# A change to a kernel

A Trainium2 kernel in raw Bass. Each change is traced through the code before it is run; then its result is given, and at the end why.

## The inputs

From the reference program:

~~~python
D_MODEL = 1024
BATCH = 1
SEQ = 1024
DEPTH = 2
DEC_BATCH = 1
DEC_SEQ = 32
PAST_LEN = 256
CHUNK = 64
N_EVEN = (DEPTH + 1) // 2
N_ODD = DEPTH // 2
EPS = 1e-6
A_CHUNK = 128
A_GROUPS = 4
A_WIDTH = D_MODEL
A_GROUP_DIM = A_WIDTH // A_GROUPS
B_HEAD_DIM = 64
B_WIDTH = D_MODEL
B_HEADS = B_WIDTH // B_HEAD_DIM
B_GROUPS = 2
B_STATE = 128
B_CONV = 4
B_CONV_DIM = B_WIDTH + 2 * B_GROUPS * B_STATE
SSD_BLOCK = 128
C_HEADS = 8
C_HEAD_DIM = D_MODEL // C_HEADS
C_WIDTH = C_HEADS * C_HEAD_DIM
Q_BLOCK = 128
EVEN_IN = 3 * A_WIDTH + B_WIDTH + B_CONV_DIM + B_HEADS
EVEN_SPLITS = (A_WIDTH, 2 * A_WIDTH, 3 * A_WIDTH, 3 * A_WIDTH + B_WIDTH, 3 * A_WIDTH + B_WIDTH + B_CONV_DIM)
ODD_IN = 4 * C_WIDTH + C_HEADS
ODD_SPLITS = (C_WIDTH, 2 * C_WIDTH, 3 * C_WIDTH, 4 * C_WIDTH)
kernel_name = "hybrid_stream_gmlp_ssd_fox_step"
~~~

The reference program's inputs, by name, type and shape:

~~~text
x_prompt: float32 [1, 1024, 1024]
x_sample: float32 [1, 32, 1024]
cache_fox_k: float32 [1, 1, 256, 8, 128]
cache_fox_v: float32 [1, 1, 256, 8, 128]
cache_fox_logf: float32 [1, 1, 256, 8]
state_ssd: float32 [1, 1, 16, 64, 128]
state_conv: float32 [1, 1, 3, 1536]
norm_pre: float32 [2, 1024]
norm_post: float32 [2, 1024]
w_in_even: float32 [1, 1024, 5648]
w_out_even: float32 [1, 2048, 1024]
gmlp_ws: float32 [1, 4, 128, 128]
gmlp_bs: float32 [1, 4, 128]
gmlp_gv: float32 [1, 4, 256]
ssd_conv_w: float32 [1, 1536, 4]
ssd_conv_b: float32 [1, 1536]
ssd_dt_bias: float32 [1, 16]
ssd_a_log: float32 [1, 16]
ssd_d: float32 [1, 16]
ssd_norm_g: float32 [1, 1024]
w_in_odd: float32 [1, 1024, 4104]
fox_b_forget: float32 [1, 8]
w_out_odd: float32 [1, 1024, 1024]
fox_gq: float32 [1, 128]
fox_gk: float32 [1, 128]
~~~

## The kernel

This version passes the check below. Parts that the changes do not touch are left out, as marked.

~~~python
import concourse.bass as bass
from concourse import mybir
from contextlib import ExitStack, contextmanager
f32 = mybir.dt.float32
f32r = mybir.dt.float32r
ALU = mybir.AluOpType
ACT = mybir.ActivationFunctionType
AX = mybir.AxisListType
P = 128
D = 1024
KT = D // P
SEQ, DEC = 1024, 32
TOK = SEQ + DEC
NB = SEQ // P
CH = TOK // 3
PAST = 256
EPS = 1e-6
EVEN_IN, XBC0, DT0 = 5648, 4096, 5632
XBC_TILES = 12
HEADS_B, GROUPS_B, HP = 16, 2, 64
A_GROUPS = 4
HEADS_C = 8
SCALE = float(P) ** -0.5
TAPS = 4
PADW = 3 + SEQ + 3 + DEC
CONVW = PADW - 3
SAMP = 3 + SEQ + 3
KEYS = SEQ + PAST + DEC
NEG = -30000.0
NEGBIG = -1e30
W_BC, W_DT, W_XZ, W_V, W_UZ, W_OE, W_F, W_QKVZ, W_OO, W_END = 0, 4, 5, 21, 29, 45, 61, 62, 94, 102
PRE0, POST0, PRE1, POST1, GSSD, CONVB, GQ, GK, CTX = 0, 8, 16, 24, 32, 40, 52, 53, 54
N_ROWS = CTX + 36
QUADS = [(0, 4, P), (4, 4, P), (8, 1, DEC)]
def tile_no(first, per, t):
    return first, per, t
def times(w, k, add):
    first, per, t = w
    return first * k + add + per * k * t
def loads_of_slot(w):
    first, per, t = w
    if per == 1:
        assert isinstance(t, int)
        first, t = first + t, 0
    return 16 * (first // 2 + 1) + 16 * (per // 2) * t
def slot(w):
    first, per, t = w
    return (first + (t if per == 1 else 0)) % 2
class Order:
    def __init__(self, eng, sem):
        self.eng, self.sem, self.base, self.n = eng, sem, 0, 0
    def __call__(self, ins):
        ins.then_inc(self.sem, 1)
        self.n += 1
        return ins
    def fence(self):
        self.eng.wait_ge(self.sem, self.base + self.n)
    @contextmanager
    def loop(self, start, end, per):
        before = self.base + self.n
        with self.eng.Fori(start, end) as t:
            self.base, self.n = before - per * start + per * t, 0
            yield t
            assert self.n == per, f"the loop's body counts {self.n}, not {per}"
        self.base, self.n = before + per * (end - start), 0
def hybrid_trunk(nc, x_prompt, x_sample, cache_k, cache_v, cache_logf, state_ssd, state_conv,
                 norm_pre, norm_post, w_in_even, w_out_even, gmlp_ws, gmlp_bs, gmlp_gv,
                 conv_w, conv_b, dt_bias, a_log, ssd_d, ssd_norm_g,
                 w_in_odd, b_forget, w_out_odd, gq, gk,
                 y_prompt, y_sample, k_prompt, v_prompt, logf_prompt, ssd_prompt, conv_prompt,
                 k_sample, v_sample, logf_sample, ssd_sample, conv_sample, gv_sample):
    ctx = ExitStack()
    ctx.enter_context(nc.allow_non_contiguous_dma(reason="small parameter vectors"))
    sems = {}
    def S(name):
        if name not in sems:
            sems[name] = ctx.enter_context(nc.semaphore(name))
        return sems[name]
    base = (nc.sbuf_base + 63) // 64 * 64
    end = nc.sbuf_usable_end
    BIG = KT * TOK * 4
# ... lines 82 to 84 left out
    A_W = A_R5 + BIG
    A_C = A_W + 6 * 4096
    def at(name, offset, shape, dt=f32):
        size = 4
        for s in shape[1:]:
            size *= s
        assert base + offset + size <= end, (name, base + offset + size - end)
        return nc.alloc_sbuf_tensor_at(name, shape, dt, offset=base + offset)
    class Region:
        def __init__(self, offset, limit):
            self.at, self.limit = offset, limit
        def __call__(self, name, shape, dt=f32):
            t = at(name, self.at, shape, dt)
            size = 4
            for s in shape[1:]:
                size *= s
            self.at += (size + 31) // 32 * 32
            assert self.at <= self.limit, (name, self.at - self.limit)
            return t
    HH = at("HH", A_H, [P, KT, TOK], f32r)
    HL = at("HL", A_H + BIG, [P, KT, TOK], f32r)
    HX = at("HX", A_H + BIG, [P, KT, TOK])
    WRAW = at("WRAW", A_W, [P, 2, KT, P])
    WH = at("WH", A_W + 8192, [P, 2, KT, P], f32r)
    WL = at("WL", A_W + 16384, [P, 2, KT, P], f32r)
    const = Region(A_C, end - base)
    IDENT = const("IDENT", [P, P])
    ONES = const("ONES", [P, P])
    COLS = const("COLS", [P, N_ROWS])
    CONVW_SB = const("CONVW", [P, XBC_TILES, TAPS])
    DCOL = const("DCOL", [P, 8])
    small = const("small", [P, 64])
    SS, MS, RT, RR = small[:, 0:9], small[:, 9:18], small[:, 18:27], small[:, 27:36]
    DTB, AL, EAL, BF = small[:, 36:37], small[:, 37:38], small[:, 38:39], small[:, 39:40]
    MX, MXR, NBIAS, RSUM, RINV = small[:, 40:44], small[:, 44:45], small[:, 45:46], small[:, 46:47], small[:, 47:48]
    c_phase = const.at
    XS = at("XS", A_R3, [P, NB + 1, D])
    r = Region(A_R4, A_W)
    SQJ = r("SQJ", [P, D])
    ROWS = r("ROWS", [P, P])
    DEXP = r("DEXP", [8, 2, HP])
    DSM = r("DSM", [8, 2])
    r = Region(A_R3, A_R5)
    CT = r("CT", [P, 2, TOK])
    BTOK = r("BTOK", [P, 2, 9, P])
    CBT = r("CBT", [P, 2, 9, P])
    m_at = r.at
    M = r("M", [P, 2, 9, P])
    BT = at("BT", m_at, [P, 2, TOK])
    ACSROW = r("ACSROW", [HEADS_B, TOK])
    XR = r("XR", [P, PADW])
    ACC = r("ACC", [P, CONVW])
    rows_at = r.at
    XC = r("XC", [P, TOK])
    XD = r("XD", [P, 9, P])
    XW = r("XW", [P, 9, P])
    YT = XW
    ST = r("ST", [P, 9, P])
    rows_end = r.at
    r = Region(c_phase, end - base)
    MASKT = r("MASKT", [P, P])
    CST = r("CST", [P, 6, XBC_TILES])
    SEL = r("SEL", [HEADS_B, 2, P])
    DECB = r("DECB", [P, HEADS_B, 9])
    DECR = r("DECR", [HEADS_B, HEADS_B, 9])
    TOKQ = r("TOKQ", [P, 4, 9, HEADS_B])
    FS = r("FS", [P, 2, P])
    FSO = r("FSO", [P, 2, P])
    SI = r("SI", [P, P])
    ZS = r("ZS", [P, TOK])
    CSO = r("CSO", [6 * XBC_TILES, P])
    r = Region(rows_at, rows_end)
    RW = [r(f"DTROW{i}", [HEADS_B, TOK]) for i in range(4)]
    r = Region(A_R5, A_W)
    RW += [r(f"DTROW{i}", [HEADS_B, TOK]) for i in range(4, 8)]
    YB = at("YB", A_R5, [P, 8, TOK])
    V = at("V", A_R3, [P, 8, 9 * P])
    YA = at("YA", A_R3, [P, 8, 9 * P])
    r = Region(A_R4, A_R5)
    VG = r("VG", [P, TOK])
    GVB = r("GVB", [P, A_GROUPS, 2 * P])
    vs_at = r.at
    SQV = r("SQV", [P, 9, 2 * P])
    VS = at("VS", vs_at, [P, 9, P])
    WS = r("WS", [P, A_GROUPS, P])
    WT = r("WT", [P, A_GROUPS, P])
    BSB = r("BSB", [P, A_GROUPS, P])
    UG = r("UG", [P, TOK])
    ZG = r("ZG", [P, TOK])
    r = Region(c_phase, end - base)
    TMP = r("TMP", [P, TOK])
    RSY = r("RSY", [P, 2, TOK])
    GSM = r("GSM", [P, 4, 16])
    YAH = at("YAH", A_R4, [P, 8, TOK], f32r)
    YAL = at("YAL", A_R5, [P, 8, TOK], f32r)
    O0 = at("O0", A_R3, [P, 8, TOK])
    XS2 = at("XS2", A_R4, [P, NB + 1, D])
    RSO = RSY[:, 0, :]
    SQA = RSY[:, 1, :]
    O1 = at("O1", A_R5, [P, 8, TOK])
    YO = at("YO", A_R4, [P, 2, 9, P])
    Y1 = at("Y1", A_R5, [P, 8, TOK])
    r = Region(A_R4, A_R5)
    QT = r("QT", [P, TOK])
    KALL = r("KALL", [P, KEYS])
    VTOK = r("VTOK", [P, 11, P])
    NFB = r("NFB", [P, KEYS])
    KTOK = at("KTOK", r.at - 4 * KEYS, [P, 9, P])
    SB = r("SB", [P, SEQ])
    PT = r("PT", [P, NB, P])
    ZSB = r("ZSB", [P, TOK])
    r = Region(A_R4, A_R5)
    FW = [r(f"FROW{i}", [HEADS_C, TOK]) for i in range(6)]
    r = Region(A_R5, A_W)
    LROW = r("LROW", [HEADS_C, KEYS])
    ONEROW = r("ONEROW", [HEADS_C, KEYS])
    LT = r("LT", [P, 9, HEADS_C])
    CLT = r("CLT", [P, 2, HEADS_C])
    r = Region(c_phase, end - base)
    TMPQ = r("TMPQ", [P, TOK])
    NFROW = r("NFROW", [HEADS_C, KEYS])
    SEL8 = r("SEL8", [HEADS_C, P])
    MASKD = r("MASKD", [P, P])
    KC = r("KC", [P, 2, P])
    PB = [ctx.enter_context(nc.psum_tensor(f"PB{i}", [P, 512], f32)) for i in range(8)]
    w_even = w_in_even[0].rearrange("(k p) e -> p k e", p=P)
    w_oe = w_out_even[0].rearrange("(s k p) e -> s p k e", s=2, p=P)
    w_odd = w_in_odd[0].rearrange("(k p) e -> p k e", p=P)
    w_oo = w_out_odd[0].rearrange("(k p) e -> p k e", p=P)
# ... lines 214 to 217 left out
    def _(sp):
        def load_w(w, src, cols=P):
            if not isinstance(w[2], int) or w[0] + w[1] * w[2] >= 2:
                sp.wait_ge(S("w_low"), times(w, 1, -1))
            sp.dma_start(WRAW[:, slot(w), :, 0:cols], src).then_inc(S(f"w_raw{slot(w)}"), 16)
        def even(col, n=P):
            return w_even[:, :, bass.ds(col, n)]
        for i, (src, rows) in enumerate([
                (norm_pre[0].rearrange("(k p) -> k p", p=P), (PRE0, 8)),
                (norm_post[0].rearrange("(k p) -> k p", p=P), (POST0, 8)),
                (norm_pre[1].rearrange("(k p) -> k p", p=P), (PRE1, 8)),
                (norm_post[1].rearrange("(k p) -> k p", p=P), (POST1, 8)),
                (ssd_norm_g[0].rearrange("(k p) -> k p", p=P), (GSSD, 8)),
                (conv_b[0].rearrange("(k p) -> k p", p=P), (CONVB, XBC_TILES)),
                (gq[0:1, :], (GQ, 1)), (gk[0:1, :], (GK, 1)),
                (state_conv[0, 0].rearrange("r (k p) -> (r k) p", p=P), (CTX, 36))]):
            sp.dma_start(ROWS[rows[0]:rows[0] + rows[1], :], src).then_inc(S("rows_in"), 16)
        sp.dma_start(DSM[:, :], ssd_d[0].rearrange("(t j) -> t j", j=2)).then_inc(S("rows_in"), 16)
        for b in range(NB):
            sp.dma_start(XS[:, b, :], xp[:, b, :]).then_inc(S(f"x_in{b}"), 16)
            if b == 1:
                load_w(tile_no(W_BC, 1, 0), even(XBC0 + 8 * P))
        sp.dma_start(XS[0:DEC, NB, :], x_sample[0]).then_inc(S(f"x_in{NB}"), 16)
        sp.dma_start(CONVW_SB[:, :, :], conv_w[0].rearrange("(t p) k -> p t k", p=P)).then_inc(S("par_in"), 16)
        sp.dma_start(DTB[0:HEADS_B, :], dt_bias[0].unsqueeze(1)).then_inc(S("par_in"), 16)
        sp.dma_start(AL[0:HEADS_B, :], a_log[0].unsqueeze(1)).then_inc(S("par_in"), 16)
        sp.dma_start(BF[0:HEADS_C, :], b_forget[0].unsqueeze(1)).then_inc(S("par_in"), 16)
        for j in range(1, 4):
            load_w(tile_no(W_BC, 1, j), even(XBC0 + (8 + j) * P))
        load_w(tile_no(W_DT, 1, 0), even(DT0, HEADS_B), HEADS_B)
        def states_out(t):
            sp.wait_ge(S("fs_out"), t + 1)
            for j, dst in enumerate((ssd_prompt, ssd_sample)):
                sp.dma_start(dst[0, 0].rearrange("(t h) p n -> t (h p) n", h=2)[t], FSO[:, j, :]) \
                    .then_inc(S("ssd_stored"), 16)
        def pair_loads(t):
            load_w(tile_no(W_XZ, 2, t), even(XBC0 + P * t))
            load_w(tile_no(W_XZ + 1, 2, t), even(3 * D + P * t))
            if not isinstance(t, int) or t > 0:
                sp.wait_ge(S("si_used"), t)
            sp.dma_start(SI[:, :], state_ssd[0, 0].rearrange("(t h) p n -> t (h p) n", h=2)[t]) \
                .then_inc(S("si_in"), 16)
        pair_loads(0)
        with sp.Fori(1, 8) as t:
            pair_loads(t)
            states_out(t - 1)
        load_w(tile_no(W_V, 1, 0), even(D))
        load_w(tile_no(W_V, 1, 1), even(D + P))
        states_out(7)
        sp.wait_ge(S("cso"), 1)
        for j, dst in enumerate((conv_prompt, conv_sample)):
            for q in range(3):
                sp.dma_start(dst[0, 0, q].rearrange("(t p) -> t p", p=P),
                             CSO[(3 * j + q) * XBC_TILES:(3 * j + q + 1) * XBC_TILES, :]).then_inc(S("conv_stored"), 16)
        sp.wait_ge(S("yb"), 8)
        sp.wait_ge(S("y_turn"), 24)
        sp.dma_start(GVB[:, :, :].rearrange("p g k -> p (g k)"),
                     gmlp_gv[0:1].rearrange("a g k -> a (g k)").broadcast_to([P, D])).then_inc(S("gv_in"), 16)
        sp.dma_start(BSB[:, :, :].rearrange("p g k -> p (g k)"),
                     gmlp_bs[0:1].rearrange("a g k -> a (g k)").broadcast_to([P, A_GROUPS * P])).then_inc(S("gv_in"), 16)
        sp.dma_start(WS[:, :, :], gmlp_ws[0].rearrange("g i j -> i g j")).then_inc(S("gv_in"), 16)
        with sp.Fori(1, 4) as i:
            for j in range(2):
                load_w(tile_no(W_V + j, 2, i), even(D + P * j + 2 * P * i))
        load_w(tile_no(W_UZ, 1, 0), even(0))
        load_w(tile_no(W_UZ, 1, 1), even(2 * D))
        sp.wait_ge(S("v_normed"), 4)
        sp.dma_start(gv_sample[0, 0].rearrange("t (k f) -> t k f", f=P), V[0:DEC, :, NB * P:]) \
            .then_inc(S("gv_stored"), 16)
        with sp.Fori(1, 8) as t:
            load_w(tile_no(W_UZ, 2, t), even(P * t))
            load_w(tile_no(W_UZ + 1, 2, t), even(2 * D + P * t))
        with sp.Fori(0, 8) as n:
            load_w(tile_no(W_OE, 2, n), w_oe[1][:, :, bass.ds(P * n, P)])
            load_w(tile_no(W_OE + 1, 2, n), w_oe[0][:, :, bass.ds(P * n, P)])
        def qkvz(h, j):
            load_w(tile_no(W_QKVZ + j, 4, h), w_odd[:, :, bass.ds(D * j + P * h, P)])
        load_w(tile_no(W_F, 1, 0), w_odd[:, :, 4 * D:4 * D + HEADS_C], HEADS_C)
        qkvz(0, 0)
        sp.wait_ge(S("p_chunk"), 3 * W_F)
        for b in range(NB):
            sp.dma_start(XS2[:, b, :], xp[:, b, :]).then_inc(S(f"x_in{b}"), 16)
        sp.dma_start(XS2[0:DEC, NB, :], x_sample[0]).then_inc(S(f"x_in{NB}"), 16)
        sp.wait_ge(S("x_turn"), 8)
        sp.dma_start(CLT[:, :, :], cache_logf[0, 0].rearrange("(b p) h -> p b h", p=P)).then_inc(S("clf_in"), 16)
        qkvz(0, 1)
        sp.wait_ge(S("lt"), 1)
        sp.dma_start(logf_prompt[0, 0].rearrange("(b p) h -> p b h", p=P), LT[:, 0:NB, :]).then_inc(S("lf_stored"), 16)
        sp.dma_start(logf_sample[0, 0], LT[0:DEC, NB, :]).then_inc(S("lf_stored"), 16)
        def out_odd_w(i, j):
            load_w(tile_no(W_OO + j, 2, i), w_oo[:, :, bass.ds(P * j + 2 * P * i, P)])
        def head(h, last=False):
            qkvz(h, 2)
            if isinstance(h, int) and h == 0:
                sp.wait_ge(S("lt"), 1)
            else:
                sp.wait_ge(S("y_read"), 9 * h)
                sp.wait_ge(S("v_stored"), 32 * h)
            sp.dma_start(KC[:, :, :], cache_k[0, 0].rearrange("(b p) h d -> p b h d", p=P)[:, :, h, :]) \
                .then_inc(S("kc_in"), 16)
            sp.dma_start(VTOK[:, NB:NB + 2, :], cache_v[0, 0].rearrange("(b p) h d -> p b h d", p=P)[:, :, h, :]) \
                .then_inc(S("vc_in"), 16)
            qkvz(h, 3)
            for j in range(2):
                out_odd_w(0, j) if last else qkvz(h + 1, j)
            sp.wait_ge(S("vt_read"), 3 * h + 3)
            sp.dma_start(v_prompt[0, 0].rearrange("(b p) h d -> p b h d", p=P)[:, :, h, :], VTOK[:, 0:NB, :]) \
                .then_inc(S("v_stored"), 16)
            sp.dma_start(v_sample[0, 0][:, h, :], VTOK[0:DEC, NB + 2, :]).then_inc(S("v_stored"), 16)
            sp.wait_ge(S("k_tok"), 3 * h + 3)
            sp.dma_start(k_prompt[0, 0].rearrange("(b p) h d -> p b h d", p=P)[:, :, h, :], KTOK[:, 0:NB, :]) \
                .then_inc(S("k_stored"), 16)
            sp.dma_start(k_sample[0, 0][:, h, :], KTOK[0:DEC, NB, :]).then_inc(S("k_stored"), 16)
        head(0)
        with sp.Fori(1, 7) as h:
            head(h)
        head(7, last=True)
        with sp.Fori(1, 4) as i:
            for j in range(2):
                out_odd_w(i, j)
        for k in range(8):
            sp.wait_ge(S("y_tok"), 3 * k + 3)
            sp.dma_start(yp[:, :, k * P:(k + 1) * P], YO[:, k % 2, 0:NB, :]).then_inc(S(f"y_stored{k % 2}"), 16)
            sp.dma_start(y_sample[0][:, k * P:(k + 1) * P], YO[0:DEC, k % 2, NB, :]).then_inc(S(f"y_stored{k % 2}"), 16)
        for name, n in (("ssd_stored", 16), ("conv_stored", 6), ("gv_stored", 1), ("lf_stored", 2),
                        ("k_stored", 16), ("v_stored", 16), ("y_stored0", 8), ("y_stored1", 8)):
            sp.wait_ge(S(name), 16 * n)
    @block.gpsimd
    def _(pool):
        order = Order(pool, S("pool_order"))
        def split_low(w):
            pool.wait_ge(S("w_high"), times(w, 1, 1))
            if not isinstance(w[2], int) or w[0] + w[1] * w[2] >= 2:
                pool.wait_ge(S("p_chunk"), times(w, 3, -3))
            pool.tensor_tensor(WL[:, slot(w), :, :], WRAW[:, slot(w), :, :], WH[:, slot(w), :, :].bitcast(f32),
                               ALU.subtract).then_inc(S("w_low"), 1)
        def split_lows(ws):
            for w in ws:
                split_low(w)
        order(pool.memset(IDENT[:, :], 0.0))
        order.fence()
        order(pool.affine_select(out=IDENT[:, :], in_=IDENT[:, :], compare_op=ALU.not_equal, fill=1.0, base=0,
                                 pattern=[[-1, P]], channel_multiplier=1))
        order(pool.memset(MASKT[:, :], 0.0))
        order.fence()
        pool.affine_select(out=MASKT[:, :], in_=MASKT[:, :], compare_op=ALU.is_ge, fill=NEG, base=0,
                           pattern=[[1, P]], channel_multiplier=-1).then_inc(S("masks"), 1)
        for w in range(W_XZ):
            split_low(tile_no(w, 1, 0))
        with pool.Fori(0, 8) as t:
            split_lows([tile_no(W_XZ + j, 2, t) for j in range(2)])
        with pool.Fori(0, 4) as i:
            split_lows([tile_no(W_V + j, 2, i) for j in range(2)])
        with pool.Fori(0, 8) as t:
            split_lows([tile_no(W_UZ + j, 2, t) for j in range(2)])
        with pool.Fori(0, 8) as n:
            split_lows([tile_no(W_OE + j, 2, n) for j in range(2)])
        split_low(tile_no(W_F, 1, 0))
        pool.wait_ge(S("h1_lo"), 8)
        order(pool.memset(MASKD[:, :], 0.0))
        order.fence()
        pool.affine_select(out=MASKD[:, :], in_=MASKD[:, :], compare_op=ALU.is_ge, fill=NEGBIG, base=0,
                           pattern=[[-1, P]], channel_multiplier=1).then_inc(S("masks"), 1)
        with pool.Fori(0, 8) as h:
            split_lows([tile_no(W_QKVZ + j, 4, h) for j in range(4)])
        with pool.Fori(0, 4) as i:
            split_lows([tile_no(W_OO + j, 2, i) for j in range(2)])
    def sample_rows(b):
        return DEC if b == NB else P
    def span(b, n=1):
        return slice(b * P, b * P + (DEC if b == NB else n * P))
    def groups_before(b):
        return b if b < 4 else (4 + 2 * (b - 4) if b < NB else 12)
    @block.tensor
    def _(pe):
        def mm(out, lhsT, rhs, start=True, stop=True):
            return pe.matmul(out, lhsT, rhs, start=start, stop=stop)
        def turn(out, in_):
            n = in_.shape[0]
            return pe.transpose(out, in_, IDENT[0:n, 0:n])
        def key_wait(rows):
            if rows <= DEC:
                pe.wait_ge(S("masks"), 1)
        def project(w, u, hi, lo, start=True, stop=True, ready=None):
# ... lines 402 to 420 left out
        for q, (b0, nb, rows) in enumerate(QUADS):
# ... lines 422 to 449 left out
        for i, row in enumerate((RW[0], RW[2], RW[3], ACSROW)):
# ... lines 451 to 456 left out
        def pair_front(g, t):
# ... lines 458 to 468 left out
            def decay_rows(n):
                j, q = ((0, 0), (0, 1), (1, 0), (1, 1), (0, 2), (1, 2))[n]
                if n >= 2:
                    pe.wait_ge(S("seg"), 6 * t + n - 1)
                b0, nb, rows = QUADS[q]
                width = nb * rows
                mm(PB[6 + n % 2][:, 0:width], SEL[:, j, :], ACSROW[:, b0 * P:b0 * P + width]).then_inc(S("bc"), 1)
            decay_rows(0)
            decay_rows(1)
            for q, (b0, nb, rows) in enumerate(QUADS):
# ... lines 479 to 482 left out
                for j in range(nb):
                    last = mm(PB[3 + q][:, j * P:(j + 1) * P], BTOK[0:rows, g, b0 + j, :], XW[0:rows, b0 + j, :])
                last.then_inc(S("ds"), 1)
            for n in range(2, 6):
                decay_rows(n)
# ... lines 488 to 524 left out
        with pe.Fori(0, 4) as i:
# ... lines 526 to 530 left out
            for j, src in enumerate((VG, UG)):
                pe.wait_ge(S("c_read2"), times(vt[j], 1, 1))
                for q, (b0, nb, rows) in enumerate(QUADS):
                    if j == 1 and q == 2:
                        pe.wait_ge(S("v_tok"), 6 * i + 1)
                    key_wait(rows)
                    for n in range(nb):
                        last = turn(PB[(3, 4, 5, 6, 7, 3)[3 * j + q]][0:rows, n * P:(n + 1) * P],
# ... lines 539 to 567 left out
        def out_sums(name, at_count):
            pe.wait_ge(S(name), at_count)
            for c in range(3):
                mm(PB[3 + c][:, 0:CH], ONES[:, :], SQA[:, c * CH:(c + 1) * CH]).then_inc(S("ss_mm"), 1)
        def out_even(n, first):
            pe_u = tile_no(W_OE, 1, n)
            project(tile_no(W_OE, 2, n), pe_u, HH, HL, stop=False, ready="yb_lo" if first else None)
            project(tile_no(W_OE + 1, 2, n), pe_u, YAH, YAL, start=False, ready="ya_lo" if first else None)
        out_even(0, True)
        with pe.Fori(1, 8) as n:
# ... lines 578 to 606 left out
        def square_sums(h, j):
            pe.wait_ge(S("n_sq"), 2 * h + j + 1)
            for c in range(3):
                last = mm(PB[3 + c][:, 0:CH], ONES[:, :], TMPQ[:, c * CH:(c + 1) * CH])
            last.then_inc(S("n_ss"), 1)
        def head(h):
            ws = [tile_no(W_QKVZ + j, 4, h) for j in range(4)]
            us = [tile_no(W_QKVZ - 8 + j, 4, h) for j in range(4)]
            if not isinstance(h, int):
                pe.wait_ge(S("y_read"), 9 * h)
            project(ws[0], us[0], HH, HL)
            project(ws[1], us[1], HH, HL)
            if isinstance(h, int):
                pe.wait_ge(S("lt"), 1)
            square_sums(h, 0)
            project(ws[2], us[2], HH, HL)
            pe.wait_ge(S("n_done"), 2 * h + 1)
            square_sums(h, 1)
            pe.wait_ge(S("c_read2"), times(us[2], 1, 1))
            for q, (b0, nb, rows) in enumerate(QUADS):
                bank, off = (6, 7, 3)[q], 0
                if q == 2:
                    pe.wait_ge(S("n_ms"), 2 * h + 2)
                key_wait(rows)
                for j in range(nb):
                    last = turn(PB[bank][0:rows, off + j * P:off + (j + 1) * P],
                                ZSB[:, (b0 + j) * P:(b0 + j) * P + rows])
                last.then_inc(S("vt_turn"), 1)
            project(ws[3], us[3], HH, HL)
            pe.wait_ge(S("n_done"), 2 * h + 2)
            for q, (b0, nb, rows) in enumerate(QUADS):
                pe.wait_ge(S("vt_read"), 3 * h + q + 1)
                key_wait(rows)
                bank, off = (6, 7, 3)[q], 0
                for j in range(nb):
                    c0 = SEQ + PAST if q == 2 else (b0 + j) * P
                    last = turn(PB[bank][0:rows, off + j * P:off + (j + 1) * P], KALL[:, c0:c0 + rows])
                last.then_inc(S("kt_turn"), 1)
            pe.wait_ge(S("kc_in"), 16 * h + 16)
            for b in range(2):
                last = turn(PB[4][:, b * P:(b + 1) * P], KC[:, b, :])
            last.then_inc(S("kc_turn"), 1)
            pe.wait_ge(S("sel8"), h + 1)
            pe.wait_ge(S("kc_done"), h + 1)
            pe.wait_ge(S("k_tok"), 3 * h + 3)
            for c in range(3):
                cols = slice(c * 512, min(KEYS, c * 512 + 512))
                last = mm(PB[3 + c][:, 0:cols.stop - cols.start], SEL8[:, :], NFROW[:, cols])
            last.then_inc(S("nf_mm"), 1)
            for c in range(3):
                pe.wait_ge(S(f"c_read{c}"), times(us[3], 1, 1))
            pe.wait_ge(S("nf"), h + 1)
            def scores(b):
                rows = sample_rows(b)
                banks = (3, 4) if b % 2 == 0 else (5, 6)
                if b >= 2:
                    pe.wait_ge(S("sm"), 9 * h + b - 1)
                q = QT[:, b * P:b * P + rows]
                key0, keys = (SEQ, PAST + DEC) if b == NB else (0, (b + 1) * P)
                for i, c0 in enumerate(range(0, keys, 512)):
                    c1 = min(c0 + 512, keys)
                    mm(PB[banks[i]][0:rows, 0:c1 - c0], q, KALL[:, key0 + c0:key0 + c1], stop=c1 < keys)
                last = mm(PB[banks[i]][0:rows, keys - rows - c0:keys - c0], IDENT[0:rows, 0:rows],
                          MASKD[0:rows, 0:rows], start=False)
                last.then_inc(S("sc_mm"), 1)
            def values(b):
                rows = sample_rows(b)
                blocks = [(j, j, P) for j in range(b + 1)] if b < NB else [(0, 8, P), (1, 9, P), (2, 10, DEC)]
                pe.wait_ge(S("pn"), 9 * h + b + 1)
                before = groups_before(b)
                pe.wait_ge(S("pt_read"), 13 * h + before)
                key_wait(rows)
                for g in range(0, len(blocks), 4):
                    for j, _, keys in blocks[g:g + 4]:
                        last = turn(PB[g // 4][0:keys, (j % 4) * P:(j % 4) * P + rows],
                                    SB[0:rows, j * P:j * P + keys])
                    last.then_inc(S("p_turn"), 1)
                out = PB[2 if b % 2 == 0 else 7]
                pe.wait_ge(S("y_read"), 9 * h + b - 1) if b >= 2 else None
                pe.wait_ge(S("pt_read"), 13 * h + before + (len(blocks) + 3) // 4)
                for i, (j, src, keys) in enumerate(blocks):
                    last = mm(out[:, 0:rows], VTOK[0:keys, src, :], PT[0:keys, j, 0:rows],
                              start=i == 0, stop=i == len(blocks) - 1)
                last.then_inc(S("pv"), 1)
            scores(0)
            for b in range(NB + 1):
                if b < NB:
                    scores(b + 1)
                values(b)
        head(0)
        with pe.Fori(1, 8) as h:
            head(h)
        def out_odd(i, j, ready=None):
            project(tile_no(W_OO + j, 2, i), tile_no(W_OO - 8 + j, 2, i), HH, HL, ready=ready)
        pe.wait_ge(S("y_read"), 72)
        out_odd(0, 0, "y1_lo")
        out_odd(0, 1)
        with pe.Fori(1, 4) as i:
            out_odd(i, 0)
            out_odd(i, 1)
        out_sums("o_sq", 16)
        pe.wait_ge(S("ss_ms"), 9)
        for k in range(8):
            pe.wait_ge(S("x2"), k + 1)
            for q, (b0, nb, rows) in enumerate(QUADS):
                if k >= 2:
                    pe.wait_ge(S("y_tok"), 3 * (k - 2) + q + 1)
                bank, off = ((3, 4, 5), (6, 7, 0))[k % 2][q], 0
                for j in range(nb):
                    last = turn(PB[bank][0:rows, off + j * P:off + (j + 1) * P],
                                O1[:, k, (b0 + j) * P:(b0 + j) * P + rows])
                last.then_inc(S("o_turn"), 1)
    @block.scalar
    def _(act):
        def copy(out, in_, scale=1.0):
            return act.activation(out, in_, ACT.Copy, scale=scale)
        order = Order(act, S("act_order"))
        def split_high(w):
            act.wait_ge(S(f"w_raw{slot(w)}"), loads_of_slot(w))
            if not isinstance(w[2], int) or w[0] + w[1] * w[2] >= 2:
                act.wait_ge(S("p_chunk"), times(w, 3, -3))
            copy(WH[:, slot(w), :, :], WRAW[:, slot(w), :, :]).then_inc(S("w_high"), 1)
        def read_chunks(w, outs, func=ACT.Copy, rows=P):
            for c in range(3):
                act.wait_ge(S("p_chunk"), times(w, 3, c + 1))
                for i, (cols, out) in enumerate(outs[c]):
                    last = act.activation(out, PB[c][0:rows, cols], func)
                last.then_inc(S(f"c_read{c}"), 1)
        def whole(t, rows=P):
            return [[(slice(0, CH), t[0:rows, c * CH:(c + 1) * CH])] for c in range(3)]
        def parted(t, prompt0, sample0):
            two = SEQ - 2 * CH
            return [[(slice(0, CH), t[:, prompt0:prompt0 + CH])],
                    [(slice(0, CH), t[:, prompt0 + CH:prompt0 + 2 * CH])],
                    [(slice(0, two), t[:, prompt0 + 2 * CH:prompt0 + SEQ]),
                     (slice(two, CH), t[:, sample0:sample0 + DEC])]]
        act.wait_ge(S("rows_turn"), 1)
        order(copy(COLS[:, :], PB[3][:, 0:N_ROWS]))
        copy(DCOL[:, :], PB[3][:, P:P + 8]).then_inc(S("cols"), 1)
        order.fence()
        for b in range(NB + 2):
            if b <= NB:
                rows = sample_rows(b)
                act.wait_ge(S(f"x_in{b}"), 16)
                if b > 0:
                    act.wait_ge(S("x_ss"), b)
                act.activation(SQJ[0:rows, :], XS[0:rows, b, :], ACT.Square, accum_out=SS[0:rows, b:b + 1]) \
                    .then_inc(S("x_ss"), 1)
            if b == 0:
                continue
            b -= 1
            rows = sample_rows(b)
            act.wait_ge(S("x_ms"), b + 1)
            act.activation(RT[0:rows, b:b + 1], MS[0:rows, b:b + 1], ACT.Sqrt).then_inc(S("x_rt"), 1)
        for w in range(2):
            split_high(tile_no(w, 1, 0))
        for q, (b0, nb, rows) in enumerate(QUADS):
# ... lines 764 to 768 left out
        def conv_silu(n, out):
            act.wait_ge(S("conv"), n + 1)
            order(act.activation(out[:, 0:SEQ], ACC[:, 0:SEQ], ACT.Silu))
            act.activation(out[:, SEQ:TOK], ACC[:, SEQ + 3:CONVW], ACT.Silu).then_inc(S("conv_act"), 1)
# ... lines 773 to 792 left out
        def log1p_exp_steps(rows, neg, e, w1, lg, name, first):
            act.wait_ge(S(name), first)
            act.activation(e, neg, ACT.Exp).then_inc(S(name + "_a"), 1)
            act.wait_ge(S(name), first + 1)
            act.activation(lg, w1, ACT.Ln).then_inc(S(name + "_a"), 1)
# ... lines 798 to 806 left out
        order(copy(TOKQ[:, 0:3, 0:NB, :], b3[:, :, 0:NB, :]))
        order(copy(TOKQ[0:DEC, 0:3, NB, :], b3[0:DEC, :, NB, :]))
        order(copy(TOKQ[:, 3, 0:NB, :], b4[:, 0:NB, :]))
        order(copy(TOKQ[0:DEC, 3, NB, :], b4[0:DEC, NB, :]))
        copy(DECB[:, :, :].rearrange("p h b -> p (h b)"), PB[4][:, 256:256 + 9 * HEADS_B]).then_inc(S("tokq"), 1)
        def read_x(t):
            act.wait_ge(S("conv"), 4 + t)
            read_chunks(tile_no(W_XZ, 2, t), parted(XR, 3, SAMP))
            split_high(tile_no(W_XZ + 2, 2, t))
        def read_gate(t):
            if isinstance(t, int) and t == 0:
                act.wait_ge(S("dt_rows"), 1)
                act.wait_ge(S("dt_turn"), 1)
            else:
                act.wait_ge(S("yb"), t)
            conv_silu(4 + t, XC)
            read_chunks(tile_no(W_XZ + 1, 2, t), whole(ZS), ACT.Silu)
            split_high(tile_no(W_XZ + 3, 2, t))
        def front(t):
            for n, (j, q) in enumerate(((0, 0), (0, 1), (1, 0), (1, 1), (0, 2), (1, 2))):
                b0, nb, rows = QUADS[q]
                act.wait_ge(S("seg"), 6 * t + n + 1)
                m = M[0:rows, j, b0:b0 + nb, 0:rows]
                act.activation(m, m, ACT.Exp).then_inc(S("mexp"), 1)
            act.wait_ge(S("fs_turn"), t + 1)
            if not isinstance(t, int) or t > 0:
                act.wait_ge(S("ssd_stored"), 32 * t)
            copy(FSO[:, :, :].rearrange("p j n -> p (j n)"), PB[5][:, 2 * P:4 * P]).then_inc(S("fs_out"), 1)
# ... lines 835 to 845 left out
        def roots(src, name, at_count, done):
            act.wait_ge(S(name), at_count)
            act.activation(src, src, ACT.Sqrt).then_inc(S(done), 1)
# ... lines 849 to 868 left out
        with order.loop(0, 8, 0) as n:
            w0, w1 = tile_no(W_OE, 2, n), tile_no(W_OE + 1, 2, n)
            split_high(tile_no(W_OE + 2, 2, n))
            read_chunks(w1, whole(O0[:, n, :]))
            split_high(tile_no(W_OE + 3, 2, n))
        roots(RSO, "ss_ms", 3, "ss_rt")
        for k in range(8):
# ... lines 876 to 883 left out
        read_chunks(tile_no(W_F, 1, 0), whole(FW[0], HEADS_C), rows=HEADS_C)
        split_high(tile_no(W_F + 2, 1, 0))
        log1p_exp_steps(HEADS_C, FW[2][:, :], FW[3][:, :], FW[4][:, :], FW[5][:, :], "fc", 1)
        def norm_steps(h, j, parts):
            if j == 1:
                act.wait_ge(S("n_done"), 2 * h + 1)
            for n, (src, dst) in enumerate(parts):
                last = act.activation(dst, src, ACT.Square)
            last.then_inc(S("n_sq"), 1)
        def norm_root(h, j):
            act.wait_ge(S("n_ms"), 2 * h + j + 1)
            act.activation(TMPQ[:, :], TMPQ[:, :], ACT.Sqrt).then_inc(S("n_rt"), 1)
        def head(h):
# ... lines 897 to 914 left out
            if not isinstance(h, int):
                act.wait_ge(S("v_stored"), 32 * h)
            for q, (b0, nb, rows) in enumerate(QUADS):
                bank, off = (6, 7, 3)[q], 0
                act.wait_ge(S("vt_turn"), 3 * h + q + 1)
                v0 = NB + 2 if q == 2 else b0
                copy(VTOK[0:rows, v0:v0 + nb, :],
                     PB[bank][0:rows, off:off + nb * P].rearrange("p (b d) -> p b d", d=P)).then_inc(S("vt_read"), 1)
            read_chunks(ws[3], whole(ZSB), ACT.Silu)
            split_high(nxt[3])
            for q, (b0, nb, rows) in enumerate(QUADS):
                bank, off = (6, 7, 3)[q], 0
                act.wait_ge(S("kt_turn"), 3 * h + q + 1)
                copy(KTOK[0:rows, b0:b0 + nb, :],
                     PB[bank][0:rows, off:off + nb * P].rearrange("p (b d) -> p b d", d=P)).then_inc(S("k_tok"), 1)
            act.wait_ge(S("kc_turn"), h + 1)
            copy(KALL[:, SEQ:SEQ + PAST], PB[4][:, 0:PAST]).then_inc(S("kc_done"), 1)
            act.wait_ge(S("nf_mm"), h + 1)
            act.wait_ge(S("k_stored"), 32 * h + 32)
            for c in range(3):
                c0, c1 = c * 512, min(KEYS, c * 512 + 512)
                last = copy(NFB[:, c0:c1], PB[3 + c][:, 0:c1 - c0])
            last.then_inc(S("nf"), 1)
            for b in range(NB + 1):
                rows = sample_rows(b)
                width = PAST + DEC if b == NB else (b + 1) * P
                act.wait_ge(S("sm"), 9 * h + b + 1)
                act.activation(SB[0:rows, 0:width], SB[0:rows, 0:width], ACT.Exp, scale=SCALE,
                               bias=NBIAS[0:rows, :], accum_out=RSUM[0:rows, :]).then_inc(S("ex"), 1)
                blocks = b + 1 if b < NB else 3
                for g in range(0, blocks, 4):
                    nb = min(4, blocks - g)
                    act.wait_ge(S("p_turn"), 13 * h + groups_before(b) + g // 4 + 1)
                    if g == 0:
                        act.wait_ge(S("pv"), 9 * h + b)
# ... lines 950 to 952 left out
                    else:
                        src = bank[:, 0:3 * P].rearrange("p (b l) -> p b l", l=P)
                        copy(PT[:, 0:2, 0:DEC], src[:, 0:2, 0:DEC])
                        last = copy(PT[0:DEC, 2, 0:DEC], src[0:DEC, 2, 0:DEC])
                    last.then_inc(S("pt_read"), 1)
        head(0)
        with act.Fori(1, 8) as h:
# ... lines 960 to 963 left out
        def out_odd(i, j, more):
            n = tile_no(W_OO + j, 2, i)
            k = 2 * i + j
            read_chunks(n, whole(O1[:, k, :]))
            if more:
                split_high(tile_no(W_OO + j + 2, 2, i))
# ... lines 970 to 985 left out
    def _(dve):
        order = Order(dve, S("dve_order"))
        def tt(out, a, b, op):
            return dve.tensor_tensor(out, a, b, op)
        def ts(out, a, s1, s2, op0, op1=ALU.bypass):
            return dve.tensor_scalar(out, a, s1, s2, op0, op1) if s2 is not None else \
                dve.tensor_scalar(out, a, s1, None, op0)
        def stt(out, a, s, b, op0, op1):
            return dve.scalar_tensor_tensor(out=out, in0=a, scalar=s, in1=b, op0=op0, op1=op1)
        order(dve.memset(ONES[:, :], 1.0))
        dve.wait_ge(S("rows_in"), 160)
# ... lines 997 to 1010 left out
        for q, (b0, nb, rows) in enumerate(QUADS):
# ... lines 1012 to 1017 left out
        def conv(n, tile, w):
            dve.wait_ge(S("c_read2"), times(w, 1, 1))
            if not isinstance(n, int) or n > 0:
                dve.wait_ge(S("conv_act"), n)
            past = COLS[:, CTX:CTX + 36].rearrange("p (r t) -> p r t", t=XBC_TILES)
            order(dve.tensor_copy(XR[:, 3 + SEQ:SAMP], past[:, :, tile]))
            order(dve.tensor_copy(CST[:, 0:3, tile], XR[:, SEQ:SEQ + 3]))
            order(dve.tensor_copy(CST[:, 3:6, tile], XR[:, SAMP + DEC - 3:SAMP + DEC]))
            order.fence()
            taps = CONVW_SB[:, tile, :]
            order(ts(ACC[:, :], XR[:, 0:CONVW], taps[:, 0:1], COLS[:, CONVB:CONVB + XBC_TILES][:, bass.ds(tile, 1)],
                     ALU.mult, ALU.add))
            for k in range(1, TAPS):
# ... lines 1031 to 1073 left out
        order(tt(RW[5][:, 0:SEQ].rearrange("h (b l) -> h b l", l=P), ends.unsqueeze(2).broadcast_to([HEADS_B, NB, P]),
                 ACSROW[:, 0:SEQ].rearrange("h (b l) -> h b l", l=P), ALU.subtract))
        tt(RW[5][:, SEQ:TOK], ACSROW[:, TOK - 1:TOK].broadcast_to([HEADS_B, DEC]), ACSROW[:, SEQ:TOK], ALU.subtract) \
            .then_inc(S("dtc"), 1)
        dve.wait_ge(S("dtc_a"), 4)
# ... lines 1079 to 1084 left out
        def heads_of(q, t, b0, nb, rows):
            return TOKQ[0:rows, q, b0:b0 + nb, bass.ds(2 * t, 2)].unsqueeze(3).broadcast_to([rows, nb, 2, HP])
        def front(g, t):
            if not isinstance(t, int) or t > 0:
                dve.wait_ge(S("bc"), 6 * t)
            if isinstance(t, int) and t == 0:
                dve.wait_ge(S("tokq"), 1)
            order(ts(SEL[:, 0, :], ONES[0:HEADS_B, :], IDENT[0:HEADS_B, bass.ds(2 * t, 1)], None, ALU.mult))
            ts(SEL[:, 1, :], ONES[0:HEADS_B, :], IDENT[0:HEADS_B, bass.ds(2 * t + 1, 1)], None, ALU.mult) \
                .then_inc(S("sel"), 1)
            for q, (b0, nb, rows) in enumerate(QUADS):
# ... lines 1096 to 1101 left out
            def decays(n):
                j, q = ((0, 0), (0, 1), (1, 0), (1, 1), (0, 2), (1, 2))[n]
                b0, nb, rows = QUADS[q]
                dve.wait_ge(S("bc"), 6 * t + n + 1)
                for i in range(nb):
                    last = stt(M[0:rows, j, b0 + i, 0:rows], PB[6 + n % 2][0:rows, i * P:i * P + rows],
                               TOKQ[0:rows, 3, b0 + i, bass.ds(2 * t + j, 1)], MASKT[0:rows, 0:rows],
                               ALU.subtract, ALU.min)
                last.then_inc(S("seg"), 1)
            decays(0)
            decays(1)
            dve.wait_ge(S("ds"), 3 * t + 3)
            if not isinstance(t, int) or t > 0:
                dve.wait_ge(S("fs_turn"), t)
# ... lines 1116 to 1119 left out
            for b in range(1, NB + 1):
# ... lines 1121 to 1123 left out
                for i in range(2):
                    cols = slice(i * HP, (i + 1) * HP)
                    ins = stt(dst[:, cols], ST[:, b, cols], DECB[:, bass.ds(2 * t + i, 1), b:b + 1].rearrange("p a b -> p (a b)"),
                              new[:, cols], ALU.mult, ALU.add)
                    if b < NB or i == 0:
# ... lines 1129 to 1137 left out
        def back(t):
# ... lines 1139 to 1148 left out
            for q, (b0, nb, rows) in enumerate(QUADS):
                cols = slice(b0 * P, b0 * P + nb * rows)
                dve.wait_ge(S("y_turn"), 3 * t + q + 1)
                stt(YB[:, t, cols], XC[:, cols], DCOL[:, bass.ds(t, 1)], PB[3 + q][:, 0:nb * rows], ALU.mult, ALU.add) \
                    .then_inc(S("yf"), 1)
            dve.wait_ge(S("yf"), 3 * t + 3)
            dve.wait_ge(S("c_read2"), times(tile_no(W_XZ + 1, 2, t), 1, 1))
            tt(YB[:, t, :], YB[:, t, :], ZS[:, :], ALU.mult).then_inc(S("yb"), 1)
        PAIR = 28
# ... lines 1158 to 1219 left out
        with order.loop(0, 4, 2) as i:
            for j in range(2):
# ... lines 1222 to 1237 left out
                tt(YA[:, t, 0:TOK], ZG[:, :], UG[:, :], ALU.mult).then_inc(S("ya"), 1)
        dve.wait_ge(S("p_chunk"), 3 * W_OE)
        for k in range(9):
            if k < 8:
# ... lines 1242 to 1246 left out
        for k in range(8):
            dve.wait_ge(S("ya_hi"), k + 1)
            tt(YAL[:, k, :], YA[:, k, 0:TOK], YAH[:, k, :].bitcast(f32), ALU.subtract).then_inc(S("ya_lo"), 1)
        def add_squares(tile, last, sem):
            order(tt(TMP[:, :], tile, tile, ALU.mult))
            order.fence()
            tt(SQA, SQA, TMP[:, :], ALU.add).then_inc(S(sem), 1)
        dve.wait_ge(S("yb_lo"), 8)
        order(dve.memset(SQA, 0.0))
        order.fence()
        with order.loop(0, 8, 1) as n:
            dve.wait_ge(S("c_read2"), times(tile_no(W_OE, 1, n), 1, 1))
            if True:
                dve.wait_ge(S("o_sq"), n)
            add_squares(O0[:, n, :], None, "o_sq")
        def rstd(first):
            for c in range(3):
                dve.wait_ge(S("ss_mm"), first + c + 1)
                ts(RSO[:, c * CH:(c + 1) * CH], PB[3 + c][:, 0:CH], 1.0 / D, EPS, ALU.mult, ALU.add) \
                    .then_inc(S("ss_ms"), 1)
            dve.wait_ge(S("ss_rt"), first // 3 + 1)
            order(dve.reciprocal(RSO, RSO))
            order.fence()
# ... lines 1270 to 1313 left out
        order(dve.tensor_copy(LT[:, 0:NB, :], PB[4][:, 0:NB * HEADS_C].rearrange("p (b h) -> p b h", h=HEADS_C)))
        dve.tensor_copy(LT[0:DEC, NB, :], PB[4][0:DEC, NB * HEADS_C:(NB + 1) * HEADS_C]).then_inc(S("lt"), 1)
        order.fence()
        dve.wait_ge(S("masks"), 2)
        dve.wait_ge(S("lf_stored"), 32)
        def head_norm(h, j, parts, gain):
            dve.wait_ge(S("n_ss"), 2 * h + j + 1)
            for c in range(3):
                last = ts(TMPQ[:, c * CH:(c + 1) * CH], PB[3 + c][:, 0:CH], 1.0 / P, EPS, ALU.mult, ALU.add)
            last.then_inc(S("n_ms"), 1)
            dve.wait_ge(S("n_rt"), 2 * h + j + 1)
            order(dve.reciprocal(TMPQ[:, :], TMPQ[:, :]))
            order.fence()
            for src, r in parts:
                last = stt(src, src, COLS[:, gain:gain + 1], r, ALU.mult, ALU.mult)
            last.then_inc(S("n_done"), 1)
        def head(h):
            head_norm(h, 0, [(QT[:, :], TMPQ[:, :])], GQ)
            ts(SEL8[:, :], ONES[0:HEADS_C, :], IDENT[0:HEADS_C, bass.ds(h, 1)], None, ALU.mult).then_inc(S("sel8"), 1)
            head_norm(h, 1, [(KALL[:, 0:SEQ], TMPQ[:, 0:SEQ]), (KALL[:, SEQ + PAST:KEYS], TMPQ[:, SEQ:TOK])], GK)
            dve.wait_ge(S("nf"), h + 1)
            for b in range(NB + 1):
                rows = sample_rows(b)
                banks = (3, 4) if b % 2 == 0 else (5, 6)
                dve.wait_ge(S("sc_mm"), 9 * h + b + 1)
                if b > 0:
                    dve.wait_ge(S("p_turn"), 13 * h + groups_before(b))
                key0, width = (SEQ, PAST + DEC) if b == NB else (0, (b + 1) * P)
                n = (width + 511) // 512
                order(dve.memset(MX[0:rows, n:n + 1], -3.0e38))
                for i in range(n):
                    c0, c1 = i * 512, min(width, i * 512 + 512)
                    order(dve.tensor_tensor_reduce(SB[0:rows, c0:c1], PB[banks[i]][0:rows, 0:c1 - c0],
                                                   NFB[0:rows, key0 + c0:key0 + c1], 1.0, -3.0e38,
                                                   ALU.add, ALU.max, MX[0:rows, i:i + 1]))
                order.fence()
                order(dve.tensor_reduce(MXR[0:rows, :], MX[0:rows, 0:n + 1], AX.X, ALU.max))
                order.fence()
                ts(NBIAS[0:rows, :], MXR[0:rows, :], -SCALE, None, ALU.mult).then_inc(S("sm"), 1)
                dve.wait_ge(S("ex"), 9 * h + b + 1)
                order(dve.reciprocal(RINV[0:rows, :], RSUM[0:rows, :]))
                order.fence()
                ts(SB[0:rows, 0:width], SB[0:rows, 0:width], RINV[0:rows, :], None, ALU.mult).then_inc(S("pn"), 1)
                dve.wait_ge(S("pv"), 9 * h + b + 1)
                tt(Y1[:, h, b * P:b * P + rows], PB[2 if b % 2 == 0 else 7][:, 0:rows], ZSB[:, b * P:b * P + rows],
                   ALU.mult).then_inc(S("y_read"), 1)
# ... lines 1360 to 1378 left out
_INS = ["x_prompt", "x_sample", "cache_fox_k", "cache_fox_v", "cache_fox_logf", "state_ssd", "state_conv",
# ... lines 1380 to 1382 left out
_OUTS = [(1, 1024, 1024), (1, 32, 1024),
# ... lines 1384 to 1387 left out
def kernel(**inputs):
# ... lines 1389 to 1394 left out
    for name in _INS:
        a = _np.ascontiguousarray(inputs[name])
        arrays[f"in_{name}_dram"] = a
        args.append(nc.dram_tensor(f"in_{name}_dram", a.shape, _mybir.dt.from_np(a.dtype), kind="ExternalInput").ap())
    for i, shape in enumerate(_OUTS):
        args.append(nc.dram_tensor(f"out_{i}_dram", shape, _mybir.dt.float32, kind="ExternalOutput").ap())
    hybrid_trunk(nc, *args)
    r = _run(nc, [arrays], core_ids=[0])
    return tuple(r.results[0][f"out_{i}_dram"] for i in range(len(_OUTS)))
~~~

## The check

Each version is built for the chip and then run in the instruction-level simulator with its race detector on. The run must end, and the outputs must be finite and agree with the reference within bounds. A version can fail by a data race, a semaphore race, a deadlock, NaN or inf, wrong values, a read of memory that it has not written, or a refusal by the build. The simulator fills memory that was never written with NaN and refuses most reads of bytes that still belong to an earlier tile. The race detector takes semaphore waits and drains, with what follows from them, as order. Queue order serves between TensorE's matmuls and transposes, except in the row-tile case below; on another engine it does not order a compute instruction's write after an earlier compute instruction's read, whatever the distance. It also counts as data races, when nothing orders them, two engines on one PSUM bank and 32-partition quadrant, reads included; two matmuls from different row tiles of one tiling mode into one bank and quadrant; and two Pool instructions in which different Q7 cores both read or both write the same 16 partitions, the cores being counted from each operand's start partition. A wait on an engine's compute instruction covers its earlier compute instructions. Most reads of SBUF or PSUM bytes last written under another tensor's name are refused, padding included.

## Change 1, to the kernel above

~~~diff
--- before.py
+++ after.py
@@ -289,7 +289,7 @@
             load_w(tile_no(W_UZ + 1, 2, t), even(2 * D + P * t))
         with sp.Fori(0, 8) as n:
             load_w(tile_no(W_OE, 2, n), w_oe[1][:, :, bass.ds(P * n, P)])
-            load_w(tile_no(W_OE + 1, 2, n), w_oe[0][:, :, bass.ds(P * n, P)])
+            load_w(tile_no(W_OE + 1, 2, n), w_oe[0][:, :, bass.ds(P * (n + 1) - P, P)])
         def qkvz(h, j):
             load_w(tile_no(W_QKVZ + j, 4, h), w_odd[:, :, bass.ds(D * j + P * h, P)])
         load_w(tile_no(W_F, 1, 0), w_odd[:, :, 4 * D:4 * D + HEADS_C], HEADS_C)
@@ -306,28 +306,29 @@
         sp.dma_start(logf_sample[0, 0], LT[0:DEC, NB, :]).then_inc(S("lf_stored"), 16)
         def out_odd_w(i, j):
             load_w(tile_no(W_OO + j, 2, i), w_oo[:, :, bass.ds(P * j + 2 * P * i, P)])
+        def head_cols(h):
+            return bass.ds(P * (h + 3) - 3 * P, P)
         def head(h, last=False):
             qkvz(h, 2)
             if isinstance(h, int) and h == 0:
                 sp.wait_ge(S("lt"), 1)
             else:
                 sp.wait_ge(S("y_read"), 9 * h)
-                sp.wait_ge(S("v_stored"), 32 * h)
-            sp.dma_start(KC[:, :, :], cache_k[0, 0].rearrange("(b p) h d -> p b h d", p=P)[:, :, h, :]) \
-                .then_inc(S("kc_in"), 16)
-            sp.dma_start(VTOK[:, NB:NB + 2, :], cache_v[0, 0].rearrange("(b p) h d -> p b h d", p=P)[:, :, h, :]) \
-                .then_inc(S("vc_in"), 16)
+                sp.wait_ge(S("v_stored"), 32 * (h + 1) - 32)
+            for past, there, sem in ((cache_k, KC[:, :, :], "kc_in"), (cache_v, VTOK[:, NB:NB + 2, :], "vc_in")):
+                sp.dma_start(there, past[0, 0].rearrange("(b p) h d -> p b (h d)", p=P)[:, :, head_cols(h)]) \
+                    .then_inc(S(sem), 16)
             qkvz(h, 3)
             for j in range(2):
                 out_odd_w(0, j) if last else qkvz(h + 1, j)
             sp.wait_ge(S("vt_read"), 3 * h + 3)
-            sp.dma_start(v_prompt[0, 0].rearrange("(b p) h d -> p b h d", p=P)[:, :, h, :], VTOK[:, 0:NB, :]) \
+            sp.dma_start(v_prompt[0, 0].rearrange("(b p) h d -> p b (h d)", p=P)[:, :, head_cols(h)], VTOK[:, 0:NB, :]) \
                 .then_inc(S("v_stored"), 16)
-            sp.dma_start(v_sample[0, 0][:, h, :], VTOK[0:DEC, NB + 2, :]).then_inc(S("v_stored"), 16)
+            sp.dma_start(v_sample[0, 0].rearrange("t h d -> t (h d)")[:, head_cols(h)], VTOK[0:DEC, NB + 2, :]).then_inc(S("v_stored"), 16)
             sp.wait_ge(S("k_tok"), 3 * h + 3)
-            sp.dma_start(k_prompt[0, 0].rearrange("(b p) h d -> p b h d", p=P)[:, :, h, :], KTOK[:, 0:NB, :]) \
+            sp.dma_start(k_prompt[0, 0].rearrange("(b p) h d -> p b (h d)", p=P)[:, :, head_cols(h)], KTOK[:, 0:NB, :]) \
                 .then_inc(S("k_stored"), 16)
-            sp.dma_start(k_sample[0, 0][:, h, :], KTOK[0:DEC, NB, :]).then_inc(S("k_stored"), 16)
+            sp.dma_start(k_sample[0, 0].rearrange("t h d -> t (h d)")[:, head_cols(h)], KTOK[0:DEC, NB, :]).then_inc(S("k_stored"), 16)
         head(0)
         with sp.Fori(1, 7) as h:
             head(h)
@@ -672,10 +673,10 @@
             def values(b):
                 rows = sample_rows(b)
                 blocks = [(j, j, P) for j in range(b + 1)] if b < NB else [(0, 8, P), (1, 9, P), (2, 10, DEC)]
-                pe.wait_ge(S("pn"), 9 * h + b + 1)
                 before = groups_before(b)
-                pe.wait_ge(S("pt_read"), 13 * h + before)
-                key_wait(rows)
+                if b < NB:
+                    pe.wait_ge(S("pn"), 9 * h + b + 1)
+                    pe.wait_ge(S("pt_read"), 13 * h + before)
                 for g in range(0, len(blocks), 4):
                     for j, _, keys in blocks[g:g + 4]:
                         last = turn(PB[g // 4][0:keys, (j % 4) * P:(j % 4) * P + rows],
@@ -689,10 +690,10 @@
                               start=i == 0, stop=i == len(blocks) - 1)
                 last.then_inc(S("pv"), 1)
             scores(0)
-            for b in range(NB + 1):
-                if b < NB:
-                    scores(b + 1)
+            for b in range(NB):
+                scores(b + 1)
                 values(b)
+            values(NB)
         head(0)
         with pe.Fori(1, 8) as h:
             head(h)
~~~

### Trace

1. Hunks, in order.
 - Sync, W_OE loads: the column start in `w_oe[0]` changes from `P * n` to `P * (n + 1) - P`.
 - Sync `head`: a new helper `head_cols(h)`. The v_stored wait is rewritten, and the two cache loads into KC and VTOK[:, NB:NB+2] become a loop. The k/v prompt and sample stores merge `(h d)` and slice columns. Semaphores kc_in, vc_in, v_stored and k_stored are touched.
 - Tensor `values(b)`: `key_wait(rows)` goes. The waits on pn and pt_read before the transposes now stand under `if b < NB`. Buffers SB and PB[0]/PB[1] are touched.
 - Tensor driver: `for b in range(NB + 1)` becomes `range(NB)` plus a trailing `values(NB)`.

2. W_OE columns: `P * (n + 1) - P` is 0 at n=0, 384 at n=3 and 896 at n=7. The old `P * n` gives the same three values. The width is P, so the last slice ends at 1024, inside the tensor. The slot and semaphore of the load are not edited.

3. Head columns: `P * (h + 3) - 3 * P` is 0 for h=0, 384 for h=3, and 896 for h=7, ending at 1024. Does merging `(h d)` keep the data the same? The last two dims of the cache are 8 heads of 128, and h is the slower one, so column 128h + d is head h, element d. The DRAM view `p b (h d)` sliced to P columns has shape [128, 2, 128] for the caches, matching KC and VTOK[:, 8:10, :]. For the prompt stores it is [128, 8, 128], matching VTOK[:, 0:8, :] and KTOK[:, 0:8, :]. For the sample stores it is [32, 128], matching the two DEC-row sources. The innermost run stays 128 contiguous floats, and nothing steps partitions in a later SBUF dim. These are the same bytes as before.

4. The v_stored wait: `32 * (h + 1) - 32` is 32h, which is 32 at h=1 and 224 at h=7. Each head increments v_stored twice by 16, so head h−1 brings it to 32h. Same threshold.

5. The loop of two loads: kc_in is raised by 16 and then vc_in by 16, in the old order and on the old queue. The tensor engine's `pe.wait_ge(S("kc_in"), 16 * h + 16)` still matches, with 16 at h=0 and 128 at h=7. No printed line waits on vc_in, and its increments are unchanged. The closing wait on the stored counts is unaffected too.

6. Driver loop: the old order was scores(0), then for each b scores(b+1) and values(b), with values(8) alone at the end. The new one gives scores(0), scores(1), values(0), ..., scores(8), values(7), values(8). The instruction sequence is identical.

7. `key_wait` removed in `values`. It acts only for rows <= 32, which here is b = 8, and waits for masks >= 1. That count is reached once IDENT and MASKT are done. In `head`, the transposes of the q=2 parts still call `key_wait(rows)` earlier on this engine, so the bytes of IDENT are already ordered.

8. pt_read at b=8, before the transposes. `groups_before(8)` is 12, so the old wait asked for 13h + 12. Does anything else hold PB[0] until ScalarE has read it? values(7) has 8 blocks, `before` is 4 + 2·3 = 10, and ahead of its matmuls it waits for `13 * h + before + (len(blocks) + 3) // 4`, which is 13h + 10 + 2 = 13h + 12. The tensor engine passes that before it issues values(8). The removed wait is therefore repeated by a standing one, and reuse of PB[0] is covered.

9. pn at b=8: the old wait asked for 9h + 9. The transposes of values(8) read `SB[0:rows, j * P:j * P + keys]` with rows 32: columns 0–127, 128–255 and 256–287. Who writes those bytes for b=8? VectorE and ScalarE do, in three writes in order: `tensor_tensor_reduce(SB[0:rows, c0:c1], ...)` with width 288 and n=1; ScalarE's Exp in place after `sm` 9h + 9; then VectorE's multiply by RINV, which raises `pn` to 9h + 9.

10. Does another wait reach those writes? The tensor engine's waits up to that point, at h=0:
 - scores(8): `sm` >= 9h + b − 1 = 7. That is the count raised for block 6.
 - values(7): `pn` >= 8, which covers VectorE through block 7's normalisation only.
 - values(7): `y_read` >= 9h + 7 − 1 = 6, and `pt_read` >= 12. The ScalarE copies behind that count belong to block 7.
 
 None of them is raised by block 8's work. The `y_read` wait of 7 and the `pt_read` wait of 13 inside values(8) stand after the transposes.

11. Could block 8's writes be held the other way, until the transposes have run? VectorE's wait before writing SB for b=8 is `dve.wait_ge(S("p_turn"), 13 * h + groups_before(b))`, which is 12 at h=0. Values(7) increments p_turn twice, from 10 to 12, so that count is met by block 7's transposes. VectorE's `sc_mm` wait is for 9, raised by scores(8), which is issued before values(7). VectorE must first finish block 7's `y_read` multiply, which waits on pv 8 from values(7)'s matmuls. By then the tensor engine may already have issued values(8)'s transposes. So the write of SB[0:32, 0:288] on VectorE and its read on TensorE are unordered in both directions. So are ScalarE's Exp and the RINV multiply with respect to that read.

12. Do ScalarE's own waits impose order? After `sm` 9 it runs Exp on SB, and then waits for p_turn 13 before copying out of PB[0]. That orders the copy after the transposes, and says nothing about the transposes against the earlier SB writes. The Trainium skill's architecture page says engines run in parallel and synchronise only through semaphores, so no queue order joins TensorE to VectorE here.

13. Does it stop before that? Every count still rises as before: p_turn by 13 per head, pn and y_read by 9, and the next head waits pn 9(h+1) + 1. No wait lacks its increment. The bytes read early hold block 7's finite probabilities in rows 0–31, columns 0–287, since its width is 1024. So neither a hang nor NaN comes from this.

14. Weighing. The DRAM views, the v_stored arithmetic, the driver loop, key_wait and the pt_read removal leave behaviour unchanged. The missing `pn` wait for b = 8 is a gap present in every head, on every schedule: TensorE's read of SB[0:32, 0:288] has no order with VectorE's and ScalarE's writes of the same bytes. The sample's outputs would also be likely to be wrong, since stale probabilities of prompt block 7 would be used, but the race at h=0 is met first. The forecast is a data race on SB.

Verdict before the run: it fails with a data race (chance of passing: 3 in 100).

### Result

The version failed with a data race.

~~~text
RaceCondition: Single-core race (core 0)
WRITE(SB_124) without proper synchronization with prior op READ(SB_124) which is PE instruction #5771, but this WRITE is only synchronized with PE instructions through #5770.
Prior Instruction I-3912 :  PE Matmult out=[dt.float32@PB0_set:[[512, 128], [1, 32]]] in=[dt.float32@IDENT_55_set:[[128, 32], [1, 32]], dt.float32@SB_124_set:[[1024, 32], [1, 128]]] start_tensor_calc=True stop_tensor_calc=True is_transpose=True tile_size=(32, 128) tile_position=(0, 0) 
Current Instruction I-8243 : DVE TENSOR_TENSOR_REDUCE_ADD_MAX out=[dt.float32@SB_124_set:[[1024, 32], [1, 288]], dt.float32@small_60_set+40:[[64, 32], [1, 1]]] in=[dt.float32@PB3_set:[[512, 32], [1, 288]], dt.float32@NFB_122_set+1024:[[1312, 32], [1, 288]], -300000000000000000000000000000000000000, 1] isa_opcode=174 verify=True op_name=TENSOR_TENSOR_REDUCE_ADD_MAX rd1_en=True subdim=0 shape=CustomDveShape.TTSS imm2=0.0 row=1 perf_max=0 stateful=False 
~~~

## Trying a fix

Steps 9 to 11 found this fault. PE #5771 is the first transpose of `values(8)`, reading SB columns 0-127 in 32 rows into PB0; the DVE write of columns 0-287 is block 8's reduce. The repair must supply `pn` at 9h + 9 ahead of that transpose.

~~~diff
--- before.py
+++ after.py
@@ -675,6 +675,6 @@
                 blocks = [(j, j, P) for j in range(b + 1)] if b < NB else [(0, 8, P), (1, 9, P), (2, 10, DEC)]
                 before = groups_before(b)
+                pe.wait_ge(S("pn"), 9 * h + b + 1)
                 if b < NB:
-                    pe.wait_ge(S("pn"), 9 * h + b + 1)
                     pe.wait_ge(S("pt_read"), 13 * h + before)
                 for g in range(0, len(blocks), 4):
~~~

With `pn` at 9h + 9 the transposes of block 8 follow the reduce, the Exp and the RINV multiply. No cycle arises: those need only `sc_mm` 9h + 9 and the matmuls of `values(7)`, both issued earlier. The `pt_read` wait stays out, since `values(7)` already waits for 13h + 12. The remaining risk is the removed `key_wait`, whose `masks` count earlier waits cover, and the merged DRAM views, which name the same bytes. Chance of passing: 95 in 100.

The patched version passed the check.

The run confirms that one `pn` wait ahead of the transposes closes the race; the patched version was not run on a chip. It cures the fault and adds no needless order. It gives up skipping `pn` for block 8 and keeps the rest of the change. The same wait could stand just before `values(NB)`. In the forecast, "those need only" is too narrow: the reduce also waits for `p_turn` 13h + 12, raised by transposes in `values(7)`.

## Why change 1 failed

The deciding rule, that a read and a write on two engines need a semaphore, comes from the Trainium skill's architecture page. Before the change, the unconditional `pe.wait_ge(S("pn"), 9 * h + b + 1)` supplied that order for the sample block as for the prompt blocks.

A chip would be harmed too: TensorE would transpose block 7's probabilities, or a mixture with scores, into the sample's attention (not run).

The trace in hindsight. The forecast of the trace was right. Steps 9 to 11 decided it. Step 8's count also holds: the patched version leaves out the `pt_read` wait at b=8 and `key_wait`, and it passes. Step 5 notes that no printed line waits on `vc_in` and that its increments are unchanged; the patched version keeps the rewritten loads, the column slices and the `v_stored` wait, and its pass bears them out together, though none was run alone. The wrong sample outputs that step 14 calls likely were not shown, since the run stopped at the race.

To carry over. When a wait is made conditional for a last trip, list each removed wait separately: one may be implied by a later wait of the previous trip, as `pt_read` is here, while another, like `pn`, is the only signal that the trip's own data has been written.
